# A change to a kernel

A Trainium2 kernel in Tile. Each change is traced through the code before it is run; then its result is given, and at the end why.

## The inputs

From the reference program:

~~~python
D_MODEL = 1024
BATCH = 1
SEQ = 256
DEPTH = 2
CTX_LEN = 256
GRID_W = 64
N_MIXERS = 2
N_HEADS = 8
HEAD_DIM = 64
V_DIM = 2 * HEAD_DIM
QK_WIDTH = N_HEADS * 2 * HEAD_DIM
V_WIDTH = N_HEADS * V_DIM
ROPE_THETA = 10000.0
ROPE_PAIRS = HEAD_DIM // 4
N_FOURIER_GROUPS = 4
FOURIER_GROUP = D_MODEL // N_FOURIER_GROUPS
D_FF = 2816
N_MOD = 9
Q_BLOCK = 128
EPS = 1e-6
N_ATTN_LAYERS = (DEPTH + N_MIXERS - 1) // N_MIXERS
N_FOURIER_LAYERS = DEPTH // N_MIXERS
DEPTH_2 = 1
CHUNK = 64
SB_BLOCK = 128
SB_HEADS = 8
SB_HEAD_DIM = 64
SB_WIDTH = SB_HEADS * SB_HEAD_DIM
RET_HEADS = 8
RET_QK_DIM = 64
RET_V_DIM = 128
RET_QK_WIDTH = RET_HEADS * RET_QK_DIM
RET_V_WIDTH = RET_HEADS * RET_V_DIM
IN_COLS = 3 * SB_WIDTH + 2 * RET_QK_WIDTH + 2 * RET_V_WIDTH
N_BRANCHES = 2
ROPE_BASE = 10000.0
N_GROUPS = 4
EXPERTS_PER_GROUP = 4
N_EXPERTS = N_GROUPS * EXPERTS_PER_GROUP
TOP_K_IN_GROUP = 2
D_FF_EXPERT = 512
_drawn_inputs = setup_inputs
def setup_inputs(seed=0):
    out = dict(first_inputs(seed))
    for name, value in second_inputs(seed + 1).items():
        if name != "x":
            out[name + "_2"] = value
    return out
def setup_inputs(seed=0):
    import zlib
    import numpy as np
    out = dict(_drawn_inputs(seed))
    spreads = {}
    factors = {'attn_q_g': 3.68,
     'attn_k_g': 4.026,
     'attn_lam_q1': 3.816,
     'attn_lam_k1': 5.071,
     'attn_lam_q2': 3.929,
     'attn_lam_k2': 8.0,
     'norm_mix_g_2': 2.679,
     'b_gate_2': 6.304,
     'ret_norm_g_2': 5.062,
     'norm_ffn_g_2': 3.184,
     'b_group_router_2': 4.149,
     'b_expert_router_2': 4.061,
     'norm_final_g_2': 2.841}
    for name, (base, spread) in spreads.items():
        noise = np.random.default_rng([zlib.crc32(name.encode()), seed]).standard_normal(out[name].shape)
        drawn = base * np.exp(spread * noise) if base else spread * noise
        out[name] = __import__('jax').numpy.asarray(drawn.astype(out[name].dtype))
    for name, factor in factors.items():
        out[name] = (out[name] * factor).astype(out[name].dtype)
    return out
~~~

## The kernel

This version passes the check below. Parts that the changes do not touch are left out, as marked.

~~~python
import math
from contextlib import ExitStack
import concourse.bass as bass
from concourse import mybir
from concourse.bass import MemoryType
F32 = mybir.dt.float32
F32R = mybir.dt.float32r
I32 = mybir.dt.int32
AF = mybir.ActivationFunctionType
ALU = mybir.AluOpType
AX = mybir.AxisListType
P = 128
D = 1024
KD = D // P
T = 256
DFF = 2816
KF = DFF // P
NH = 8
EPS = 1e-6
# ... lines 20 to 22 left out
NSLOT = NE * CAP
LAMBDA_INIT = 0.8 - 0.6 * math.exp(-0.3 * 0)
class Body:
    def __init__(self, tc, A, out, stop=None, dbg=None):
        self.tc, self.nc, self.A, self.out = tc, tc.nc, A, out
        self.stop, self.dbg = stop, dbg
    def split(self, hi, lo, src):
        nc = self.nc
        nc.scalar.copy(hi, src)
        nc.vector.tensor_tensor(lo, src, hi.bitcast(F32), op=ALU.subtract)
    def raw_unit(self, src, shape):
        n = 1
        for s in shape[1:]:
            n *= s
        t = self.wp.tile([P, 2048], F32, name="raw", tag="raw", bufs=self.raw_bufs)
        v = t[:, :n]
        if len(shape) == 3:
            v = v.rearrange("p (k c) -> p k c", c=shape[2])
        elif len(shape) == 4:
            v = v.rearrange("p (k a c) -> p k a c", a=shape[2], c=shape[3])
        if len(shape) == 4:
            for a in range(shape[2]):
                self.nc.sync.dma_start(v[:, :, a], src[:, :, a])
        else:
            self.nc.sync.dma_start(v, src)
        return t[:, :n]
    def split_unit(self, src, shape):
        raw = self.raw_unit(src, shape)
        n = raw.shape[1]
        hi = self.wp.tile([P, 2048], F32R, name="whi", tag="whi", bufs=self.split_bufs)[:, :n]
        lo = self.wp.tile([P, 2048], F32R, name="wlo", tag="wlo", bufs=self.split_bufs)[:, :n]
        self.split(hi, lo, raw)
        c = n // shape[1]
        return [x.rearrange("p (k c) -> p k c", c=c) for x in (hi, lo)]
    def three(self, out, wh, wl, xh, xl, start, stop, weights_move=False):
        mm = self.nc.tensor.matmul
        for n, (w, x) in enumerate(((wh, xh), (wh, xl), (wl, xh))):
# ... lines 60 to 66 stand in the diff
        self.nc.tensor.transpose(out, in_, self.ident)
# ... lines 68 to 112 stand in the diff
        whos = [0, 1] if ys else [0]
        acc = {w: wp.tile([P, 512], F32, name=f"macc{w}", bufs=1) for w in whos}
        for u in range(2):
            raw = self.raw_unit(self.wmod[layer][:, u * 4:u * 4 + 4, j * 512:(j + 1) * 512], (P, 4, 512))
            raw = raw.rearrange("p (k c) -> p k c", c=512)
            for k in range(4):
                kk = 4 * u + k
                for w in whos:
                    s = self.silc[:, kk, w:w + 1]
                    if kk == 0:
                        nc.vector.tensor_scalar(acc[w], raw[:, k], s, None, op0=ALU.mult)
                    else:
                        nc.vector.scalar_tensor_tensor(acc[w], raw[:, k], s, acc[w], op0=ALU.mult, op1=ALU.add)
        ps = self.smtile("mod")
        for w in whos:
            for f in range(4):
                nc.tensor.matmul(ps[:, 4 * w + f:4 * w + f + 1], acc[w][:, f * P:(f + 1) * P], self.ones_col,
                                 start=w == 0 and f == 0, stop=w == whos[-1] and f == 3, skip_group_check=True)
        o = grp * 8 + half * 4
        for w in whos:
            nc.vector.tensor_tensor(self.modc[layer, w][:, o:o + 4], ps[:, 4 * w:4 * w + 4],
                                    self.bmod[layer][:, o:o + 4], op=ALU.add)
    def mod_chunk_pe(self, layer, j):
        nc, wp = self.nc, self.wp
        grp, half = divmod(j, 2)
        ps = self.mmtile("modp")
        for u in range(2):
            raw = self.raw_unit(self.wmod[layer][:, u * 4:u * 4 + 4, j * 512:(j + 1) * 512], (P, 4, 512))
            raw = raw.rearrange("p (k c) -> p k c", c=512)
# ... lines 142 to 148 stand in the diff
            nc.tensor.matmul(p2[:, 2 * f:2 * f + 2], part[:, f * P:(f + 1) * P], self.modsel,
                             start=f == 0, stop=f == 3, skip_group_check=True)
        o = grp * 8 + half * 4
        v = p2[:, 0:8].rearrange("p (f w) -> p w f", w=2)
        for w in range(2):
            nc.vector.tensor_tensor(self.modc[layer, w][:, o:o + 4], v[:, w], self.bmod[layer][:, o:o + 4],
                                    op=ALU.add)
    def mod_scale(self, layer, w, n):
        t = self.acols[layer, w, n]
        g = (3 * n + 1) * 8
        self.nc.vector.scalar_tensor_tensor(t, self.modc[layer, w][:, g:g + 8], 1.0,
                                            self.ng[:, (layer * 3 + n) * 8:(layer * 3 + n) * 8 + 8],
                                            op0=ALU.add, op1=ALU.mult)
    def mod_half(self, layer, w, n):
        g = (3 * n + 2) * 8
        v = self.modc[layer, w][:, g:g + 8]
# ... lines 165 to 182 stand in the diff
        for part in parts:
            hid = []
            for blk in range(part // 2):
                c0 = (f0 + 2 * blk) * P
                if N == T:
                    pair = [self.mmtile("gu") for _ in range(2)]
                    acc = lambda a, j: pair[j][:, a * T:(a + 1) * T]
                else:
                    pair = [[self.mmtile("gu") for _ in range(2)] for _ in range(2)]
# ... lines 192 to 204 stand in the diff
                    hf = wk.tile([P, N], F32, name="hf", bufs=2)
                    nc.vector.tensor_tensor(hf, acc(1, j), sg, op=ALU.mult)
                    h = wk.tile([P, 2, N], F32R, name="hid", bufs=parts[0] + 1)
                    self.split(h[:, 0], h[:, 1], hf)
                    hid.append(h)
                self.fill()
            for half in range(2):
                if N == T:
                    banks = [self.mmtile("dn") for _ in range(2)]
                    acc = lambda d: banks[d // 2][:, (d % 2) * T:(d % 2 + 1) * T]
                else:
                    banks = [self.mmtile("dn") for _ in range(4)]
                    acc = lambda d: banks[d][:, :]
                k0 = 0
                while k0 < part:
                    nk = min(4, part - k0)
                    wh, wl = self.split_unit(dn[:, f0 + k0:f0 + k0 + nk, half * 512:half * 512 + 512], (P, nk, 512))
                    order = [(d, k) for d in range(4) for k in range(nk)]
                    for d, k in order:
                        s = slice(d * P, (d + 1) * P)
                        h = hid[k0 + k]
                        self.three(acc(d), wh[:, k, s], wl[:, k, s], h[:, 0], h[:, 1],
                                   start=k0 + k == 0 and (d % 2 == 0 or N != T), stop=k0 + k == part - 1)
                    k0 += nk
                for d in range(4):
                    dd = half * 4 + d
                    for w, r in enumerate(res):
                        nc.vector.scalar_tensor_tensor(r[:, dd], acc(d)[:, w * T:(w + 1) * T],
                                                       self.mcol(layer, w, 3 * n + 2, dd), r[:, dd],
# ... lines 234 to 251 stand in the diff
            acc = lambda d: banks[d // 2][:, (d % 2) * T:(d % 2 + 1) * T]
        else:
            banks = [self.mmtile("fm") for _ in range(4)]
            acc = lambda d: banks[d][:, :]
        for u in range(nk // 4):
            wh, wl = self.split_unit(wv[:, 4 * u:4 * u + 4], (P, 4, 512))
            for d2 in range(2):
                for k in range(4):
                    for d in (2 * d2, 2 * d2 + 1):
                        kk = 4 * u + k
                        s = slice(d * P, (d + 1) * P)
                        self.three(acc(d), wh[:, k, s], wl[:, k, s], rhs(kk, 0), rhs(kk, 1),
                                   start=kk == 0 and (d % 2 == 0 or N != T), stop=kk == nk - 1)
        for d in range(4):
            done(d, acc(d))
    def chunk_tm(self, wv, lhs, nt, done):
        banks = [self.mmtile("tm") for _ in range(nt)]
        for u in range(2):
            wh, wl = self.split_unit(wv[:, 4 * u:4 * u + 4], (P, 4, 512))
            for t in range(nt):
                for k in range(4):
                    kk = 4 * u + k
                    self.three(banks[t], wh[:, k], wl[:, k], lhs(kk, 0, t), lhs(kk, 1, t),
                               start=kk == 0, stop=kk == KD - 1, weights_move=True)
        for t in range(nt):
            done(t, banks[t])
    def run(self):
        tc, nc, A = self.tc, self.nc, self.A
        with ExitStack() as ctx:
# ... lines 281 to 290 stand in the diff
                    return self.dump()
                self.block2()
                if self.stop:
                    return self.dump()
            if self.stop == "b2":
                return
            self.moe()
    def dump(self):
        self.nc.sync.dma_start(self.dbg.rearrange("(k p) t -> p k t", p=P), self.xT)
# ... lines 300 to 314 stand in the diff
        nc.vector.memset(self.mhalf, -0.5)
        ps = self.smtile("crow")
# ... lines 317 to 350 stand in the diff
            t = cp.tile([P, 72], F32, name=f"bmod{l}")
            p_ = self.smtile("bm")
            nc.tensor.transpose(p_[:, 0:72], bm[l], self.ident[:72, :72])
            nc.vector.tensor_copy(t, p_[:, 0:72])
            self.bmod.append(t)
        self.vc = cp.tile([P, nv], F32, name="vcols")
        p_ = self.smtile("vr")
        nc.tensor.transpose(p_[:, 0:nv], vr[:nv], self.ident[:nv, :nv])
        nc.vector.tensor_copy(self.vc, p_[:, 0:nv])
        self.ng = self.vc[:, 0:48]
        self.modc, self.acols = {}, {}
# ... lines 362 to 367 stand in the diff
    def vcol(self, name, k=0):
        o = self.voff[name] + k
        return self.vc[:, o:o + 1]
    def lam_rows(self):
# ... lines 372 to 378 stand in the diff
            nc.vector.scalar_tensor_tensor(j, r[:, 2 * n, :], 1.0, r[:, 2 * n + 1, :], op0=ALU.mult, op1=ALU.mult,
                                           accum_out=s[:, n:n + 1])
        self.lams = s
    def lam_col(self):
        nc, cp = self.nc, self.cp
        e = cp.tile([1, 2], F32, name="lame")
        nc.scalar.activation(e, self.lams, AF.Exp)
        n = cp.tile([1, 1], F32, name="lamn")
        nc.vector.tensor_tensor(n, e[:, 1:2], e[:, 0:1], op=ALU.subtract)
        nc.vector.tensor_scalar(n, n, -LAMBDA_INIT, None, op0=ALU.add)
        one = cp.tile([1, P], F32, name="lamo")
        nc.vector.memset(one, 1.0)
        ps = self.smtile("lam")
        nc.tensor.matmul(ps[:, 0:1], one, n, start=True, stop=True)
        t = cp.tile([P, 1], F32, name="nlam")
        nc.vector.tensor_copy(t, ps[:, 0:1])
        return t
    def layers(self):
        tc, nc, A = self.tc, self.nc, self.A
        with ExitStack() as c0:
# ... lines 399 to 408 stand in the diff
                            p_ = self.mmtile("xt")
                            for k in range(4):
                                o = t * D + (4 * q + k) * P
# ... lines 412 to 466 stand in the diff
        tc, nc, A = self.tc, self.nc, self.A
        wk = c0.enter_context(tc.tile_pool(name="att", bufs=1))
        def const(name, shape):
            t = wk.tile(list(shape), F32, name=name)
            nc.sync.dma_start(t, A[name])
            return t
        sin = const("asin", (P, T))
# ... lines 474 to 477 left out
        b64 = const("b64", (P, 2))
        tabs = {}
        for n in ("qg", "kg"):
# ... lines 481 to 485 left out
        subg = wk.tile([P, 1], F32, name="subg8")
        nc.vector.tensor_scalar(subg, self.vcol("subg"), 1.0 - LAMBDA_INIT, None, op0=ALU.mult)
# ... lines 488 to 490 left out
        h = wk.tile([P, 2, KD, 2 * T], F32R, name="hbig", tag="hbig")
        for w, r in enumerate((self.xT, self.yT)):
            self.norm(lambda k: r[:, k], lambda k: self.acols[0, w, 1][:, k:k + 1],
# ... lines 494 to 498 left out
        def rope(raw, n, dst_t):
# ... lines 500 to 502 left out
            t1 = wk.tile([P, T], F32, name="ro1", tag="w256", bufs=7)
            nc.vector.tensor_tensor(t1, raw, ct, op=ALU.mult)
            t2 = wk.tile([P, T], F32, name="ro2", tag="w256", bufs=7)
            nc.vector.tensor_tensor(t2, rot[:, :T], sin, op=ALU.mult)
            nc.vector.tensor_tensor(dst_t, t1, t2, op=ALU.add)
        def rstds(sq, nt):
            s = self.smtile("ss")
# ... lines 510 to 512 left out
            ms = wk.tile([P, 8], F32, name="ms8", bufs=2)
# ... lines 514 to 517 left out
        def k_done(c):
            def f(d, ap):
                hd = 4 * c + d
                raw = wk.tile([P, 2 * T], F32, name="kraw", tag="w512", bufs=5)
                nc.scalar.copy(raw, ap)
                sq = wk.tile([P, 2 * T], F32, name="ksq", tag="w512", bufs=5)
                nc.vector.tensor_tensor(sq, raw, raw, op=ALU.mult)
                r = rstds(sq, 4)
                rx = wk.tile([P, 8, 64], F32, name="rx", tag="w512", bufs=5)
                nc.vector.tensor_copy(rx, r.unsqueeze(2).to_broadcast([P, 8, 64]))
                rb = self.smtile("rb")
                for t in range(4):
                    lh = rx[:, 2 * t:2 * t + 2].rearrange("p a b -> p (a b)")
                    nc.tensor.matmul(rb[:, t * P:(t + 1) * P], lh, self.ident, start=t == 0, stop=t == 3,
                                     skip_group_check=True)
                t3 = wk.tile([P, T], F32, name="ro3", tag="w256", bufs=7)
                rope(raw[:, :T], "kg", t3)
                nc.vector.tensor_tensor(kT[:, hd, :T], t3, rb[:, :T], op=ALU.mult)
                nc.vector.scalar_tensor_tensor(kT[:, hd, T:], raw[:, T:], self.vcol("kg"), rb[:, T:],
                                               op0=ALU.mult, op1=ALU.mult)
            return f
        def q_done(c):
            def f(d, ap):
                hd = 4 * c + d
                raw = wk.tile([P, 2 * T], F32, name="kraw", tag="w512", bufs=5)
                nc.scalar.copy(raw[:, :T], ap)
                sq = wk.tile([P, 2 * T], F32, name="ksq", tag="w512", bufs=5)
                nc.vector.tensor_tensor(sq[:, :T], raw[:, :T], raw[:, :T], op=ALU.mult)
                r = rstds(sq, 2)
                nc.vector.tensor_scalar(rq8[:, hd], r[:, 0:4], 0.125, None, op0=ALU.mult)
                rope(raw[:, :T], "qg", qT[:, hd])
            return f
        for c in range(2):
            self.chunk_fm(wq[:, :, D + 512 * c:D + 512 * c + 512], lambda k, hl: h[:, hl, k, :], 2 * T, k_done(c))
            self.chunk_fm(wq[:, :, 512 * c:512 * c + 512], lambda k, hl: h[:, hl, k, :T], T, q_done(c))
        def scores(hd, aT):
# ... lines 554 to 560 stand in the diff
                    nc.vector.reduce_max(mx, ps, axis=AX.X)
                    sc = rq8[:, hd, 2 * t + c:2 * t + c + 1]
                    nb = wk.tile([P, 1], F32, name="nb", bufs=3)
                    nc.vector.tensor_scalar(nb, mx, sc, -1.0, op0=ALU.mult, op1=ALU.mult)
                    e = wk.tile([P, 2 * T], F32, name="pex", tag="w512", bufs=5)
                    nc.scalar.activation(e, ps, AF.Exp, scale=sc, bias=nb, accum_out=sm[:, c:c + 1])
                    ex.append(e)
                r = wk.tile([P, 2], F32, name="rsm", bufs=2)
                nc.vector.reciprocal(r, sm)
                nc.vector.tensor_tensor(r[:, 1:2], r[:, 1:2], nlam, op=ALU.mult)
                a = wk.tile([P, 2 * T], F32, name="amat", tag="w512", bufs=5)
                nc.vector.tensor_scalar(a, ex[0], r[:, 0:1], None, op0=ALU.mult)
                nc.vector.scalar_tensor_tensor(a, ex[1], r[:, 1:2], a, op0=ALU.mult, op1=ALU.add)
                tp = self.smtile("atp")
                for kt in range(4):
                    self.transpose(tp[:, kt * P:(kt + 1) * P], a[:, kt * P:(kt + 1) * P])
# ... lines 577 to 587 stand in the diff
                          lambda t, ap, c=c: nc.scalar.copy(v[:, t, c * 512:(c + 1) * 512], ap))
# ... lines 589 to 599 stand in the diff
            nc.scalar.activation(sq, po[:, :T], AF.Square)
            s = self.smtile("ss")
            for t in range(2):
                nc.tensor.matmul(s[:, t:t + 1], sq[:, t * P:(t + 1) * P], od, start=t == 0, stop=t == 1,
                                 skip_group_check=True)
            ms = wk.tile([P, 8], F32, name="ms8", bufs=2)
            nc.vector.tensor_scalar(ms[:, :2], s[:, :2], EPS, None, op0=ALU.add)
            r = wk.tile([P, 8], F32, name="rs8", bufs=2)
            self.pow_rsqrt(r[:, :2], ms[:, :2])
            rb = self.bcast_cols(r, 2)
            of = wk.tile([P, T], F32, name="of", tag="w256", bufs=7)
            nc.vector.tensor_tensor(of, ob, rb[:, :T], op=ALU.mult)
            self.split(oT[:, 0, hd, :T], oT[:, 1, hd, :T], of)
        self.project(A["attn_w_o"][0], lambda k, hl: oT[:, hl, k, :T], lambda d: self.mcol(0, 0, 5, d))
    def fourier(self):
        tc, nc, A = self.tc, self.nc, self.A
        with tc.tile_pool(name="fou", bufs=1) as wk:
# ... lines 617 to 619 left out
            self.split(dft[0], dft[1], raw)
            h = wk.tile([P, 2, KD, T], F32R, name="hT")
            self.norm(lambda k: self.xT[:, k], lambda k: self.acols[1, 0, 1][:, k:k + 1],
                      lambda k: self.mcol(1, 0, 3, k), lambda k, hl: h[:, hl, k], wk)
            X = wk.tile([P, 2, 2, 4, 512], F32R, name="X")
            for g in range(4):
                for t in range(2):
                    ps = self.mmtile("f1")
# ... lines 628 to 633 left out
            for g in range(4):
                for e in range(2):
                    ps = self.mmtile("f2")
# ... lines 637 to 646 left out
    def block2(self):
        tc, nc, A = self.tc, self.nc, self.A
        with tc.tile_pool(name="b2", bufs=1) as wk:
            def const(name, shape):
                t = wk.tile(list(shape), F32, name=name)
                nc.sync.dma_start(t, A[name])
                return t
# ... lines 654 to 662 left out
            h = wk.tile([P, 2, KD, T], F32R, name="hT", tag="h16", bufs=1)
# ... lines 664 to 677 left out
            def qk(ps, q, k, hd):
                s = slice(64 * (hd % 2), 64 * (hd % 2) + 64)
                b = hd // 2
                mm = nc.tensor.matmul
# ... lines 682 to 684 left out
            def stick(hd):
# ... lines 686 to 700 left out
                mm = nc.tensor.matmul
# ... lines 702 to 711 left out
            def stick_pair(b):
                po = self.mmtile("sbo")
                for i in range(2):
                    hd = 2 * b + i
# ... lines 716 to 718 left out
                    mm = nc.tensor.matmul
# ... lines 720 to 727 left out
                def f(d, ap):
                    n = 4 * c + d
                    nc.scalar.activation(gt[:, n], ap, AF.Exp, scale=-1.0, bias=nbg[:, n:n + 1])
                    nc.gpsimd.tensor_scalar(gt[:, n], gt[:, n], 1.0, None, op0=ALU.add)
                    nc.vector.reciprocal(gt[:, n], gt[:, n])
# ... lines 733 to 743 left out
            def rot_done(dst, scale):
                def f(d, ap):
                    raw = wk.tile([P, T], F32, name="rraw", tag="w256", bufs=8)
                    nc.scalar.activation(raw, ap, AF.Copy, scale=scale)
                    rp = self.smtile("rrot")
                    nc.tensor.matmul(rp[:, :T], rperm, raw, start=True, stop=True)
                    t1 = wk.tile([P, T], F32, name="rt1", tag="w256", bufs=8)
                    nc.gpsimd.tensor_tensor(t1, raw, rcos, op=ALU.mult)
                    t2 = wk.tile([P, T], F32, name="rt2", tag="w256", bufs=8)
                    nc.vector.tensor_tensor(t2, rp[:, :T], rsin, op=ALU.mult)
                    nc.vector.tensor_tensor(dst[:, d], t1, t2, op=ALU.add)
# ... lines 755 to 764 left out
                    nc.gpsimd.tensor_scalar(rg[:, n], rg[:, n], self.vcol("ret", n), None, op0=ALU.mult)
# ... lines 766 to 769 left out
            for hd in range(NH):
                s_ = self.mmtile("rs")
# ... lines 772 to 776 left out
                po = self.mmtile("ro")
# ... lines 778 to 786 left out
                ss = self.smtile("ss")
# ... lines 788 to 809 left out
        tc, nc, A = self.tc, self.nc, self.A
        mm = nc.tensor.matmul
# ... lines 812 to 814 left out
            def const(name, shape):
                t = wk.tile(list(shape), F32, name=name)
                nc.sync.dma_start(t, A[name])
                return t
# ... lines 819 to 918 left out
            S = wk.tile([P, 2, NSLOT], F32R, name="S")
# ... lines 920 to 1087 left out
    A = {k: nc.dram_tensor(f"in_{k}_dram", s, F32, kind="ExternalInput").ap() for k, s in shapes.items()}
# ... lines 1089 to 1102 left out
~~~

## The check

Each version is built for the chip and then run in the instruction-level simulator with its race detector on. The run must end, and the outputs must be finite and agree with the reference within bounds. A version can fail by a data race, a semaphore race, a deadlock, NaN or inf, wrong values, a read of memory that it has not written, or a refusal by the build. The simulator fills memory that was never written with NaN and refuses most reads of bytes that still belong to an earlier tile. Tile gives a tile its slot at its first write; tiles of one tag take their slots in the order in which the code first writes them, while other ready work may be reordered; a deadlock over slots is found when the kernel is built.

## Change 1, to the kernel above

~~~diff
--- before.py
+++ after.py
@@ -60,7 +60,9 @@
             a, b = (x, w) if weights_move else (w, x)
             mm(out, a, b, start=start and n == 0, stop=stop and n == 2, skip_group_check=True)
     def mmtile(self, name="mm"):
-        return self.ps.tile([P, 512], F32, name=name, tag="mm", bufs=6)
+        return self.ps.tile([P, 512], F32, name=name, tag="mm", bufs=4)
+    def attile(self, name="at"):
+        return self.ps.tile([P, 512], F32, name=name, tag="at", bufs=2)
     def smtile(self, name="sm"):
         return self.ps.tile([P, 512], F32, name=name, tag="sm", bufs=2)
     def transpose(self, out, in_):
@@ -68,45 +70,52 @@
     def pow_rsqrt(self, out, ms):
         n = ms.shape[1]
         self.nc.gpsimd.tensor_tensor(out, ms, self.mhalf[:, :n], op=ALU.pow)
-    def rstd_bcast(self, squares, ntok, wk):
-        nc = self.nc
-        nt = ntok // P
-        ss = self.smtile("ss")
-        for k in range(KD):
-            sq = squares(k)
-            for t in range(nt):
-                nc.tensor.matmul(ss[:, t:t + 1], sq[:, t * P:(t + 1) * P], self.ones_col,
-                                 start=k == 0 and t == 0, stop=k == KD - 1 and t == nt - 1,
-                                 skip_group_check=True)
-        ms = wk.tile([P, 4], F32, name="ms", bufs=2)
-        nc.vector.tensor_scalar(ms[:, :nt], ss[:, :nt], 1.0 / D, EPS, op0=ALU.mult, op1=ALU.add)
-        r = wk.tile([P, 4], F32, name="rs", bufs=2)
-        self.pow_rsqrt(r[:, :nt], ms[:, :nt])
-        return self.bcast_cols(r, nt)
     def bcast_cols(self, r, nt):
         rb = self.smtile("rb")
         for t in range(nt):
             self.nc.tensor.matmul(rb[:, t * P:(t + 1) * P], r[:, t:t + 1].to_broadcast([P, P]),
                                   self.ident, start=t == 0, stop=t == nt - 1, skip_group_check=True)
         return rb
-    def norm(self, src, acol, bcol, dst, wk, keep=None, tag=None, nb=3):
+    def rstd(self, src, wk, tag=None, nb=3):
         nc = self.nc
-        def squares(k):
+        nt = T // P
+        sqs, acc = [], None
+        for k in range(KD):
             s = wk.tile([P, T], F32, name="sq", tag=tag or "sq", bufs=nb)
             nc.scalar.activation(s, src(k), AF.Square)
-            return s
-        rb = self.rstd_bcast(squares, T, wk)
+            if k == 0:
+                acc = s
+            elif k < KD - 2:
+                nc.gpsimd.tensor_tensor(acc, acc, s, op=ALU.add)
+            else:
+                sqs.append(s)
+        ss = self.smtile("ss")
+        sqs = [acc] + sqs
+        for n, s in enumerate(sqs):
+            for t in range(nt):
+                nc.tensor.matmul(ss[:, t:t + 1], s[:, t * P:(t + 1) * P], self.ones_col,
+                                 start=n == 0 and t == 0, stop=n == len(sqs) - 1 and t == nt - 1,
+                                 skip_group_check=True)
+        ms = wk.tile([P, 2], F32, name="ms", bufs=2)
+        nc.vector.tensor_scalar(ms, ss[:, :nt], 1.0 / D, EPS, op0=ALU.mult, op1=ALU.add)
+        r = wk.tile([P, 2], F32, name="rs", bufs=2)
+        self.pow_rsqrt(r, ms)
+        return self.bcast_cols(r, nt)
+    def norm(self, src, acol, bcol, dst, wk, keep=None, tag=None, nb=3, rb=None):
+        nc = self.nc
+        if rb is None:
+            rb = self.rstd(src, wk, tag, nb)
         for k in range(KD):
+            t = keep(k) if keep else wk.tile([P, T], F32, name="nt", tag=tag or "nt", bufs=nb)
+            nc.vector.scalar_tensor_tensor(t, src(k), acol(k), rb[:, :T], op0=ALU.mult, op1=ALU.mult)
+            if dst is None:
+                continue
             if bcol is None:
-                t2 = keep(k) if keep else wk.tile([P, T], F32, name="nt2", tag=tag or "nt2", bufs=nb)
-                nc.vector.scalar_tensor_tensor(t2, src(k), acol(k), rb[:, :T], op0=ALU.mult, op1=ALU.mult)
+                self.split(dst(k, 0), dst(k, 1), t)
             else:
-                t1 = wk.tile([P, T], F32, name="nt1", tag=tag or "nt1", bufs=nb)
-                nc.vector.tensor_tensor(t1, src(k), rb[:, :T], op=ALU.mult)
-                t2 = wk.tile([P, T], F32, name="nt2", tag=tag or "nt2", bufs=nb)
-                nc.gpsimd.tensor_scalar(t2, t1, acol(k), bcol(k), op0=ALU.mult, op1=ALU.add)
-            if dst is not None:
-                self.split(dst(k, 0), dst(k, 1), t2)
+                nc.scalar.activation(dst(k, 0), t, AF.Identity, bias=bcol(k))
+                nc.vector.scalar_tensor_tensor(dst(k, 1), t, bcol(k), dst(k, 0).bitcast(F32),
+                                               op0=ALU.add, op1=ALU.subtract)
     def mod_chunk(self, layer, j, ys):
         nc, wp = self.nc, self.wp
         grp, half = divmod(j, 2)
@@ -142,7 +151,7 @@
             for k in range(4):
                 nc.tensor.matmul(ps[32 * k:32 * k + 32, :], self.silc32[:, 4 * u + k, :], raw[:, k],
                                  start=u == 0, stop=u == 1, tile_position=(0, 32 * k), skip_group_check=True)
-        part = wp.tile([P, 512], F32, name="mpart", tag="macc0", bufs=1)
+        part = self.rp.tile([P, 512], F32, name="mpart", bufs=2)
         nc.scalar.copy(part, ps)
         p2 = self.smtile("mod")
         for f in range(4):
@@ -165,18 +174,18 @@
         self.nc.vector.tensor_scalar(v, v, 0.5, None, op0=ALU.mult)
     def mcol(self, layer, w, grp, k):
         return self.modc[layer, w][:, grp * 8 + k:grp * 8 + k + 1]
-    def fill(self, n=1):
-        for _ in range(n):
-            if self.fillers:
-                self.fillers.pop(0)()
-    def ffn(self, layer, n, w_gu, w_d, ys, wk, parts, hT):
+    def fill(self):
+        if self.fillers:
+            for f in self.fillers.pop(0):
+                f()
+    def ffn(self, layer, n, w_gu, w_d, ys, wk, parts, hT, rbs=(None, None)):
         nc = self.nc
         N = 2 * T if ys else T
         res = [self.xT, self.yT] if ys else [self.xT]
         for w, r in enumerate(res):
             self.norm(lambda k: r[:, k], lambda k: self.acols[layer, w, n][:, k:k + 1],
                       lambda k: self.mcol(layer, w, 3 * n, k),
-                      lambda k, hl: hT[:, hl, k, w * T:(w + 1) * T], wk)
+                      lambda k, hl: hT[:, hl, k, w * T:(w + 1) * T], wk, rb=rbs[w])
         gu = w_gu.rearrange("(k p) (a f) -> p k a f", p=P, a=2)
         dn = w_d.rearrange("(f p) c -> p f c", p=P)
         f0 = 0
@@ -192,13 +201,15 @@
                     acc = lambda a, j: pair[j][a][:, :]
                 for u in range(2):
                     wh, wl = self.split_unit(gu[:, 4 * u:4 * u + 4, :, c0:c0 + 256], (P, 4, 2, 256))
-                    for j in range(2):
-                        for k in range(4):
-                            kk = 4 * u + k
-                            for a in range(2):
-                                s = slice(a * 256 + j * P, a * 256 + (j + 1) * P)
-                                self.three(acc(a, j), wh[:, k, s], wl[:, k, s], hT[:, 0, kk, :N], hT[:, 1, kk, :N],
-                                           start=kk == 0 and (a == 0 or N != T), stop=kk == KD - 1)
+                    order = [(j, k) for j in range(2) for k in range(4)]
+                    if u == 0:
+                        order = [(j, k) for k in range(4) for j in range(2)]
+                    for j, k in order:
+                        kk = 4 * u + k
+                        for a in range(2):
+                            s = slice(a * 256 + j * P, a * 256 + (j + 1) * P)
+                            self.three(acc(a, j), wh[:, k, s], wl[:, k, s], hT[:, 0, kk, :N], hT[:, 1, kk, :N],
+                                       start=kk == 0 and (a == 0 or N != T), stop=kk == KD - 1)
                 for j in range(2):
                     sg = wk.tile([P, N], F32, name="sg", bufs=2)
                     nc.scalar.activation(sg, acc(0, j), AF.Silu)
@@ -234,18 +245,31 @@
                                                        op0=ALU.mult, op1=ALU.add)
                 self.fill()
             f0 += part
-    def project(self, w, rhs, gate, nk=KD):
+    def project(self, w, rhs, gate):
         nc = self.nc
         wv = w.rearrange("(k p) c -> p k c", p=P)
-        for half in range(2):
-            def done(d, ap, half=half):
-                dd = half * 4 + d
-                if gate is None:
-                    nc.vector.tensor_tensor(self.xT[:, dd], ap, self.xT[:, dd], op=ALU.add)
-                else:
-                    nc.vector.scalar_tensor_tensor(self.xT[:, dd], ap, gate(dd), self.xT[:, dd],
-                                                   op0=ALU.mult, op1=ALU.add)
-            self.chunk_fm(wv[:, :, half * 512:(half + 1) * 512], rhs, T, done, nk)
+        banks = [self.mmtile("pr") for _ in range(4)]
+        for u in range(2):
+            for half in range(2):
+                wh, wl = self.split_unit(wv[:, 4 * u:4 * u + 4, half * 512:(half + 1) * 512], (P, 4, 512))
+                for d2 in range(2):
+                    for k in range(4):
+                        for d in (2 * d2, 2 * d2 + 1):
+                            kk = 4 * u + k
+                            s = slice(d * P, (d + 1) * P)
+                            b = banks[2 * half + d2][:, (d % 2) * T:(d % 2 + 1) * T]
+                            self.three(b, wh[:, k, s], wl[:, k, s], rhs(kk, 0), rhs(kk, 1),
+                                       start=kk == 0 and d % 2 == 0, stop=kk == KD - 1)
+                    if u == 0:
+                        continue
+                    for d in (2 * d2, 2 * d2 + 1):
+                        dd = half * 4 + d
+                        b = banks[2 * half + d2][:, (d % 2) * T:(d % 2 + 1) * T]
+                        if gate is None:
+                            nc.vector.tensor_tensor(self.xT[:, dd], b, self.xT[:, dd], op=ALU.add)
+                        else:
+                            nc.vector.scalar_tensor_tensor(self.xT[:, dd], b, gate(dd), self.xT[:, dd],
+                                                           op0=ALU.mult, op1=ALU.add)
     def chunk_fm(self, wv, rhs, N, done, nk=KD):
         if N == T:
             banks = [self.mmtile("fm") for _ in range(2)]
@@ -281,10 +305,8 @@
             self.ctx = ctx
             self.cp = ctx.enter_context(tc.tile_pool(name="const", bufs=1))
             self.ps = ctx.enter_context(tc.tile_pool(name="psum", bufs=1, space=MemoryType.PSUM))
-            with tc.tile_pool(name="rows", bufs=1) as self.rp:
-                self.setup()
             with ExitStack() as c2:
-                self.raw_bufs, self.split_bufs = 5, 3
+                self.raw_bufs, self.split_bufs = 4, 3
                 self.wp = c2.enter_context(tc.tile_pool(name="w", bufs=1))
                 self.layers()
                 if self.stop:
@@ -300,15 +322,41 @@
     def setup(self):
         nc, A, cp = self.nc, self.A, self.cp
         dma = nc.sync.dma_start
-        def const(name, shape):
-            t = cp.tile(list(shape), F32, name=name)
-            dma(t, A[name])
-            return t
-        self.ident = const("ident", (P, P))
-        rows = self.rp.tile([16, P], F32, name="crows")
+        dma2 = nc.gpsimd.dma_start
+        rp = self.rp
+        rows = rp.tile([16, P], F32, name="crows")
         dma(rows[0:8], A["c"].rearrange("o (k p) -> (o k) p", p=P))
         dma(rows[8:16], A["c_ctx"].rearrange("(k p) -> k p", p=P))
-        self.modsel = const("modsel", (P, 2))
+        self.ident = cp.tile([P, P], F32, name="ident")
+        dma(self.ident, A["ident"])
+        bm = []
+        vr = rp.tile([107, P], F32, name="vrows")
+        self.voff = {}
+        o = 0
+        for name, n, ap in (
+            ("ng", 48, A["norm_g"].rearrange("l n (k p) -> (l n k) p", p=P)),
+            ("nmix", 8, A["norm_mix_g_2"].rearrange("l (k p) -> (l k) p", p=P)),
+            ("nffn", 8, A["norm_ffn_g_2"].rearrange("l (k p) -> (l k) p", p=P)),
+            ("ret", 8, A["ret_norm_g_2"].rearrange("l (k p) -> (l k) p", p=P)),
+            ("bgate", 16, A["b_gate_2"].rearrange("l (k p) -> (l k) p", p=P)),
+            ("subg", 1, A["attn_sub_g"]),
+        ):
+            dma2(vr[o:o + n], ap)
+            self.voff[name] = o
+            o += n
+            if name == "ng":
+                self.modsel = cp.tile([P, 2], F32, name="modsel")
+                dma2(self.modsel, A["modsel"])
+                for l in range(2):
+                    r = rp.tile([72, P], F32, name=f"bmrows{l}")
+                    dma2(r, A["b_mod"][l].rearrange("(r p) -> r p", p=P))
+                    bm.append(r)
+        for name, src in (("qg", "attn_q_g"), ("kg", "attn_k_g")):
+            dma2(vr[o:o + 1, 0:64], A[src])
+            dma2(vr[o:o + 1, 64:128], A[src])
+            self.voff[name] = o
+            o += 1
+        nv = o
         self.ones_col = cp.tile([P, 1], F32, name="ones_col")
         nc.vector.memset(self.ones_col, 1.0)
         self.mhalf = cp.tile([P, 64], F32, name="mhalf")
@@ -317,34 +365,9 @@
         nc.tensor.transpose(ps[:, 0:16], rows, self.ident[:16, :16])
         self.silc = cp.tile([P, 8, 2], F32, name="silc")
         nc.scalar.activation(self.silc, ps[:, 0:16].rearrange("p (w k) -> p k w", w=2), AF.Silu)
-        self.silc32 = cp.tile([P, 8, 32], F32, name="silc32")
+        self.silc32 = rp.tile([P, 8, 32], F32, name="silc32")
         nc.vector.memset(self.silc32, 0.0)
         nc.vector.tensor_copy(self.silc32[:, :, 0:2], self.silc)
-        bm = []
-        for l in range(2):
-            r = self.rp.tile([72, P], F32, name=f"bmrows{l}")
-            dma(r, A["b_mod"][l].rearrange("(r p) -> r p", p=P))
-            bm.append(r)
-        vr = self.rp.tile([107, P], F32, name="vrows")
-        o = 0
-        self.voff = {}
-        for name, n, ap in (
-            ("ng", 48, A["norm_g"].rearrange("l n (k p) -> (l n k) p", p=P)),
-            ("nmix", 8, A["norm_mix_g_2"].rearrange("l (k p) -> (l k) p", p=P)),
-            ("nffn", 8, A["norm_ffn_g_2"].rearrange("l (k p) -> (l k) p", p=P)),
-            ("ret", 8, A["ret_norm_g_2"].rearrange("l (k p) -> (l k) p", p=P)),
-            ("bgate", 16, A["b_gate_2"].rearrange("l (k p) -> (l k) p", p=P)),
-            ("subg", 1, A["attn_sub_g"]),
-        ):
-            dma(vr[o:o + n], ap)
-            self.voff[name] = o
-            o += n
-        for name, src in (("qg", "attn_q_g"), ("kg", "attn_k_g")):
-            dma(vr[o:o + 1, 0:64], A[src])
-            dma(vr[o:o + 1, 64:128], A[src])
-            self.voff[name] = o
-            o += 1
-        nv = o
         self.xT = cp.tile([P, KD, T], F32, name="xT")
         self.bmod = []
         for l in range(2):
@@ -362,6 +385,8 @@
         for l, w in ((0, 0), (0, 1), (1, 0)):
             self.modc[l, w] = cp.tile([P, 72], F32, name=f"modc{l}{w}")
             for n in range(3):
+                if (w, n) == (1, 2):
+                    continue
                 self.acols[l, w, n] = cp.tile([P, 8], F32, name=f"acol{l}{w}{n}")
         self.wmod = [A["w_mod"][l].rearrange("(k p) c -> p k c", p=P) for l in range(2)]
         self.lam_rows()
@@ -372,7 +397,7 @@
         nc, A, cp = self.nc, self.A, self.cp
         r = self.rp.tile([1, 4, 64], F32, name="lamr")
         for n, name in enumerate(("attn_lam_q1", "attn_lam_k1", "attn_lam_q2", "attn_lam_k2")):
-            nc.sync.dma_start(r[:, n, :], A[name])
+            nc.gpsimd.dma_start(r[:, n, :], A[name])
         s = cp.tile([1, 2], F32, name="lams")
         j = self.rp.tile([1, 64], F32, name="lamj")
         for n in range(2):
@@ -399,10 +424,10 @@
             yp = c0.enter_context(tc.tile_pool(name="y", bufs=1))
             self.yp = yp
             self.yT = yp.tile([P, 2, KD, T], F32, name="yv", tag="yv")[:, 0]
-            with ExitStack() as c1:
-                wk = c1.enter_context(tc.tile_pool(name="f1", bufs=1))
-                stage = {}
-                for w, (name, dst) in enumerate((("x", self.xT), ("ctx", self.yT))):
+            rbs = []
+            with tc.tile_pool(name="rows", bufs=1, side="right") as self.rp:
+                self.setup()
+                for name, dst in (("x", self.xT), ("ctx", self.yT)):
                     st = self.raw_unit(A[name][0].rearrange("(t p) d -> p t d", p=P), (P, 2, D))
                     for t in range(2):
                         for q in range(2):
@@ -412,55 +437,47 @@
                                 self.transpose(p_[:, k * P:(k + 1) * P], st[:, o:o + P])
                             eng = nc.vector.tensor_copy if (t + q) % 2 else nc.scalar.copy
                             eng(dst[:, 4 * q:4 * q + 4, t * P:(t + 1) * P], p_.rearrange("p (k t) -> p k t", k=4))
-                for j in range(4):
+                for r in (self.xT, self.yT):
+                    rb = self.rstd(lambda k: r[:, k], self.rp)
+                    sb = self.wp.tile([P, T], F32, name="rb0", tag=f"macc{len(rbs)}", bufs=1)
+                    nc.vector.tensor_copy(sb, rb[:, :T])
+                    rbs.append(sb)
+                for j in (2, 3, 0, 1):
                     self.mod_chunk_pe(0, j)
-                for w in range(2):
-                    self.mod_scale(0, w, 0)
-                def seq(layer, js, ys, post=()):
-                    out = []
-                    for j in js:
-                        out.append(lambda j=j: self.mod_chunk(layer, j, ys))
-                    def last(f=out[-1]):
-                        f()
-                        for g in post:
-                            g()
-                    out[-1] = last
-                    return out
-                f = []
-                f += seq(0, (4, 5), True, [lambda: self.mod_half(0, 0, 0), lambda: self.mod_half(0, 1, 0)])
-                f += seq(0, (6, 7), True)
-                f += seq(0, (8, 9), True, [lambda: self.mod_scale(0, 0, 1), lambda: self.mod_scale(0, 1, 1)])
-                f += seq(0, (10, 11), False)
-                f += seq(0, (12, 13), False)
-                f += seq(0, (14, 15), False, [lambda: self.mod_scale(0, 0, 2)])
-                f += seq(0, (16, 17), False, [lambda: self.mod_half(0, 0, 2)])
-                f += seq(1, (0, 1), False)
-                f += seq(1, (2, 3), False, [lambda: self.mod_scale(1, 0, 0)])
-                g = seq(1, (4, 5), False, [lambda: self.mod_half(1, 0, 0)])
-                g += seq(1, (6, 7), False)
-                g += seq(1, (8, 9), False, [lambda: self.mod_scale(1, 0, 1)])
-                g += seq(1, (10, 11), False)
-                g += seq(1, (12, 13), False)
-                g += seq(1, (14, 15), False, [lambda: self.mod_scale(1, 0, 2)])
-                g += seq(1, (16, 17), False, [lambda: self.mod_half(1, 0, 2)])
-                self.fillers = f
+                    if j == 3:
+                        for w in range(2):
+                            self.mod_scale(0, w, 0)
+            M = lambda l, j, ys=False: lambda: self.mod_chunk(l, j, ys)
+            H = lambda l, w, n: lambda: self.mod_half(l, w, n)
+            S = lambda l, w, n: lambda: self.mod_scale(l, w, n)
+            first = [
+                [M(0, 4, True)], [M(0, 5, True), H(0, 0, 0), H(0, 1, 0)], [M(0, 6, True)], [M(0, 7, True)],
+                [M(0, 8, True)], [M(0, 9, True), S(0, 0, 1), S(0, 1, 1)],
+                [M(0, 10), M(0, 11)], [M(0, 12), M(0, 13)], [M(0, 14), M(0, 15), S(0, 0, 2)],
+                [M(0, 16), M(0, 17), H(0, 0, 2)], [M(1, 0)], [M(1, 1)], [M(1, 2)], [M(1, 3), S(1, 0, 0)],
+                [M(1, 4)], [M(1, 5), H(1, 0, 0)],
+            ]
+            second = [[], [M(1, 6)], [], [M(1, 7)], [], [M(1, 8)], [], [M(1, 9), S(1, 0, 1)], [], [M(1, 10)], [M(1, 11)]]
+            third = [[], [M(1, 12)], [], [M(1, 13)], [], [M(1, 14)], [], [M(1, 15), S(1, 0, 2)], [], [M(1, 16)],
+                     [M(1, 17), H(1, 0, 2)]]
+            self.fillers = first
+            with tc.tile_pool(name="f1", bufs=1) as wk:
                 hT = wk.tile([P, 2, KD, 2 * T], F32R, name="hT")
-                self.ffn(0, 0, A["ffn1_w_gu"][0], A["ffn1_w_d"][0], True, wk, (8, 8, 6), hT)
-                self.fill(len(self.fillers))
+                self.ffn(0, 0, A["ffn1_w_gu"][0], A["ffn1_w_d"][0], True, wk, (8, 8, 6), hT, rbs)
             if self.stop == "f1":
                 return
             self.attention(c0)
         if self.stop == "attn":
             return
-        self.fillers = g
-        for layer, n, name in ((0, 2, "ffn2"), (1, 0, "ffn1"), (1, 1, "fourier"), (1, 2, "ffn2")):
+        for layer, n, name, fill in ((0, 2, "ffn2", second), (1, 0, "ffn1", third), (1, 1, "fourier", []),
+                                     (1, 2, "ffn2", [])):
             if n == 1:
                 self.fourier()
             else:
+                self.fillers = fill
                 with tc.tile_pool(name=f"f{layer}{n}", bufs=1) as wk:
                     hT = wk.tile([P, 2, KD, T], F32R, name="hT")
                     self.ffn(layer, n, A[f"{name}_w_gu"][layer], A[f"{name}_w_d"][layer], False, wk, (22,), hT)
-                    self.fill(len(self.fillers))
             if self.stop == f"{layer}{name}":
                 return
     def attention(self, c0):
@@ -554,7 +571,7 @@
             for t in range(2):
                 ex, sm = [], wk.tile([P, 2], F32, name="smx", bufs=2)
                 for c in range(2):
-                    ps = self.mmtile("sc")
+                    ps = self.attile("sc")
                     s = slice(64 * c, 64 * c + 64)
                     nc.tensor.matmul(ps, qT[s, hd, t * P:(t + 1) * P], kT[s, hd, :], start=True, stop=True)
                     mx = wk.tile([P, 1], F32, name="mx", bufs=3)
@@ -577,11 +594,11 @@
                 nc.scalar.copy(aT[:, :, t * P:(t + 1) * P], tp.rearrange("p (k t) -> p k t", k=4))
         aTs = {}
         def sc_step(hd):
-            aTs[hd] = wk.tile([P, 4, T], F32, name="aT", bufs=2)
+            aTs[hd] = wk.tile([P, 4, T], F32, name="aT", bufs=4)
             scores(hd, aTs[hd])
         v = self.yp.tile([P, 4, D], F32, name="yv", tag="yv")
-        sc_step(0)
-        sc_step(1)
+        for hd in range(4):
+            sc_step(hd)
         for c in range(2):
             self.chunk_tm(wq[:, :, 2 * D + 512 * c:2 * D + 512 * c + 512],
                           lambda k, hl, t: h[:, hl, k, t * P:(t + 1) * P], 4,
@@ -589,11 +606,11 @@
         oT = wk.tile([P, 2, KD, 2 * T], F32R, name="oT", tag="hbig")
         for hd in range(NH):
             aT = aTs[hd]
-            po = self.mmtile("av")
+            po = self.attile("av")
             for kt in range(4):
                 nc.tensor.matmul(po[:, :T], v[:, kt, hd * P:(hd + 1) * P], aT[:, kt], start=kt == 0, stop=kt == 3)
-            if hd + 2 < NH:
-                sc_step(hd + 2)
+            if hd + 4 < NH:
+                sc_step(hd + 4)
             ob = wk.tile([P, T], F32, name="ob", tag="w256", bufs=7)
             nc.scalar.activation(ob, po[:, :T], AF.Copy, scale=subg)
             sq = wk.tile([P, T], F32, name="osq", tag="w256", bufs=7)
~~~

### Trace

1. Hunks in order.
- PSUM: tag "mm" 6→4, new tag "at" with 2, "sm" stays 2.
- `rstd_bcast` removed; `rstd` added, with squares summed on gpsimd. `norm` gets `rb=`, one tile "nt", and Identity plus a fused subtract for the split.
- `mod_chunk_pe`: `part` moves from wp tag "macc0" to `self.rp`, bufs 2.
- `fill` pops a list of functions; `ffn` takes `rbs`; gate/up order is k-major at u=0.
- `project`: `nk` dropped, four "pr" banks held across both halves.
- `run`/`setup`: raw_bufs 5→4; "rows" pool moved into `layers` on the right side; several loads issued from gpsimd; `silc32` in `rp`; `acols[0,1,2]` not made.
- `layers`: early rstd of xT and yT into tags macc0/macc1; filler tables rewritten.
- `attention`: sc and av on "at"; aT bufs 2→4; four heads scored ahead.

2. PSUM budget. 4+2+2 = 8 tiles of [P,512] F32, 2 KiB each, which is exactly the eight 2 KiB banks that the Trainium skill's PSUM page gives.
Does any printed user need five live "mm" tiles? `ffn` with ys: `pair` is 2×2 = 4, then "dn" 4. The pair's last reads (Silu and the `hf` product) depend on no dn bank, so they release. `chunk_fm` at 2T: 4. `chunk_tm` with nt=4: 4. `project`: 4. In `k_done` the first access is `nc.scalar.copy(raw, ap)`; `rb` and `ss` are smtiles. The rope's `rot` allocation is left out; even as an "mm" tile it follows that copy, which is the bank's last read. The MoE's PSUM use is left out. The printed demand tops out at 4.

3. `rstd` slots, nb=3. k=0: `acc = s` takes one slot. k=1 and k=2 take the other two. k=3 needs a slot: s1 ends with the gpsimd add, so it frees. k=4 and k=5 likewise. k=6 and k=7 satisfy `k >= KD - 2`, so both are held for the matmuls: acc + s6 + s7 = 3. Would strict rotation block k=3 on acc's slot? Slots come from a free pool, so a released slot is taken and acc is not waited on. Demand is exactly 3. No caller with nb=2 is printed.

4. `rstd` values. Matmuls: n=0 acc (squares 0..5), n=1 s6, n=2 s7, each over t=0,1. Start is set only at n=0,t=0. Column t=1 at n=0 has no start but its bits were just cleared, so it overwrites; later trips add. That is the one-start rule for disjoint columns on the Trainium skill's PSUM page. The gpsimd operands are SBUF only. `ms` and `r` are [P,2]; `mhalf[:, :2]` fits; `bcast_cols(r, 2)` reads columns 0 and 1, both written.

5. `norm`. Before: src·rb·acol + bcol. Now t = src·acol·rb, hi = Identity(t + bcol) rounded to F32R, lo = (t + bcol) − hi. ScalarE computes func(scale·in + bias), so both use the same fp32 sum and hi+lo is preserved. VectorE has at most one PSUM input (`rb`). `keep` would lose the bias if a caller gave both keep and bcol; printed callers with bcol pass `wk` or continue in left-out lines. With bcol None, keep gets exactly the old value.

6. Precomputed `rbs`. `sb` of x goes to tag macc0, of ctx to macc1, both [P,256] in slots sized for [P,512]. `acc` in `mod_chunk` has names macc0 and macc1, bufs 1. Could a filler wait for ever on a slot held by rb? Both norms precede the first `self.fill()` in `ffn`, and their reads need only rb, xT/yT and `modc`, all written beforehand. `part` no longer uses macc0, so the four `mod_chunk_pe` calls do not queue behind rbs. Closed by the move to `self.rp.tile`.

7. Rows pool lifetime. `silc32` is read only in `mod_chunk_pe`, called for j in (2,3,0,1) inside the with. `vrows`, `bmrows`, `crows`, `lamr`, `lamj` are consumed in `setup`. `lams`, `silc`, `modsel`, `ng` sit in `cp`. `mod_scale(0,w,0)` needs group 1, chunks 2 and 3: called at j==3, after both. vrows: 48+8+8+8+16+1+2 = 91 = nv, all rows written before the transpose of `vr[:nv]`. The `side="right"` keyword is not exercised elsewhere in the printed code, so its acceptance is a small residual doubt.

8. Fillers. f1 has parts (8,8,6): (4+2)+(4+2)+(3+2) = 17 fills against 16 entries, so all drain without the removed final drain. First dn update reads group 2: chunks 4 and 5 and the halves are entries 1 and 2, and four fills precede it. Later phases have 11+2 = 13 fills against 11 entries in each of `second` and `third`.
Consumers: attention reads groups 3, 4, 5 of layer 0 (chunks 6..11, in `first`); ffn2 layer 0 reads 12..17 with S and H (`first`); layer 1 n=0 reads 0..5 with S and H (`first`); fourier reads 6..11 with S (`second`); the last ffn reads 12..17 (`third`). `acols[0,1,2]` is never named. The lambdas bind their arguments as parameters. No read of an unwritten column.

9. `project`. u=0 half 0 writes banks 0,1; half 1 writes banks 2,3; u=1 continues the sums. Start at kk==0 for even d clears the bank; odd d at k=0 overwrites its other half. No second start follows. Updates run only at u=1, and every dd from 0 to 7 is covered once. A left-out caller passing `nk` would be refused at build; the printed caller does not.

10. `ffn` order at u=0: k outer, j, then a. N==T: each `pair[j]` bank starts at kk=0,a=0, and a=1 overwrites cleared bits before k=1. N=2T: each bank starts on its own. Sums are the same.

11. Attention. "at": po(hd) takes a slot, then `sc_step(hd + 4)` needs four sc tiles in turn. Can po block them? sc tiles can cycle through the other slot, each freed by its Exp; po's own readers (ob, sq) need only w256 slots. No cycle.
aT: aTs[4] is first written after po(0)'s matmuls, the last reads of aTs[0]; the middle trip hd=3 frees aTs[3] for aTs[7]; from hd=4 none is added. `v` still follows the norm's reads of yT, and oT the last reads of h.

12. Space. aT grows 2×4 KiB = 8 KiB; raw shrinks by 8 KiB (2048·4 bytes), so attention is level. f1: hT 32 + hid 36 + sg/hf 8 + sq/nt 6 = 82 KiB, with w 84 and y 16: 182 KiB plus constants of roughly a dozen, under about 208 KiB.

13. Weighing. No printed line yields a fault. The riskiest new access is the three-slot "sq" scheme, closed by `elif k < KD - 2` holding exactly acc plus two. What remains is unseen: MoE PSUM use under four "mm" banks, left-out callers of `norm` and `project`, and the side argument. The forecast is a pass.

Verdict before the run: it passes the check (chance of passing: 77 in 100).

### Result

The version passed the check.

## Why change 1 passed

A near version deadlocked:

~~~text
DeadlockException: Deadlock detected!
Tile mpart_276 (needed by I-277, InstTensorCopy from kernel.py::155) is waiting for a slot of tag 'macc0' of pool 'w' (bufs=1); all of that tag's slots are held by rb0_224.
Tile macc1_551 (needed by I-555, InstTensorScalarPtr from kernel.py::132) is waiting for a slot of tag 'macc1' (without tag= or offset=, a tile's tag is its name) of pool 'w' (bufs=1); all of that tag's slots are held by rb0_261.
Tile whi_645 (needed by I-647, InstTensorCopy from kernel.py::31) is waiting for a slot of tag 'whi' (without tag= or offset=, a tile's tag is its name) of pool 'w' (bufs=3); all of that tag's slots are held by whi_429, whi_484, whi_590.
[cut]
~~~

From that version to this one:

~~~diff
--- before.py
+++ after.py
@@ -152,5 +152,5 @@
                 nc.tensor.matmul(ps[32 * k:32 * k + 32, :], self.silc32[:, 4 * u + k, :], raw[:, k],
                                  start=u == 0, stop=u == 1, tile_position=(0, 32 * k), skip_group_check=True)
-        part = wp.tile([P, 512], F32, name="mpart", tag="macc0", bufs=1)
+        part = self.rp.tile([P, 512], F32, name="mpart", bufs=2)
         nc.scalar.copy(part, ps)
         p2 = self.smtile("mod")
~~~

The easiest place to break is the slot of tag `macc0` in pool `w`, which has `bufs=1`. The new code parks the x statistics there: `sb = self.wp.tile([P, T], F32, name="rb0", tag=f"macc{len(rbs)}", bufs=1)`. Those bytes are last read by `norm(..., rb=rbs[w])` at the head of the first `ffn`, which also needs `acol(k)` and `bcol(k)`, columns that come only from the four `mod_chunk_pe` calls, `acol(k)` by way of `mod_scale`.

In the near version, `part = wp.tile([P, 512], F32, name="mpart", tag="macc0", bufs=1)` sat inside those calls. The copy into `part` needs the slot, the slot waits for the norm, and the norm waits for columns that come out of `part`. The message names the first wait: `mpart_276` waits for tag `macc0`, held by `rb0_224`. The norm's need of `part` is read from the code. The `macc1_551` and `whi_645` entries are likely downstream.

`part = self.rp.tile([P, 512], F32, name="mpart", bufs=2)` breaks the cycle. It takes a tag of its own in the "rows" pool, which stays open over all four calls. The later `macc0` and `macc1` tiles come from `mod_chunk` fillers, coded after both norms, so they wait on reads that can finish.

The rule, that a tile waits while all its tag's slots are held, comes from the message. Tile found the deadlock while building, so no program existed.

On a chip. No chip run of this version is shown, and a pass in the simulator leaves that open.

The trace in hindsight. Step 6 decided it: "`part` no longer uses macc0" names the line the near version lacked, though the full circle through `acols` and `modc` was not written out. Step 13 ranked the three-slot "sq" scheme as riskiest instead.

False in step 6: "their reads need only rb, xT/yT and modc". The norms also read `self.acols`, written by `mod_scale` before them.

False in step 12: "sq/nt 6" and "182 KiB". Both `rbs` are given in f1, so `rstd` does not run there and "sq" is not allocated; "nt" takes 3 KiB, and the sums are 79 and 179 KiB.

The pass settles for this build the `side="right"` doubt and the left-out callers and PSUM users in steps 2, 3, 5 and 9. Step 3 gave no source for its free-pool claim; the pass agrees with it.

To carry over. When a long-lived tile is parked in a one-slot tag, list the other tiles of that tag first written before its last read, and check whether that read depends on any of them.
